# A change to a kernel

A Trainium2 kernel in raw Bass. Each change is traced through the code before it is run; then its result is given, and at the end why.

## The inputs

From the reference program:

~~~python
D_MODEL = 1024
BATCH = 1
SEQ = 128
DEPTH = 2
DEC_BATCH = 1
DEC_SEQ = 256
PAST_LEN = 128
GRID_W = 64
EPS = 1e-6
HEADS_A = 4
DK_A = 128
DV_A = 128
CONV_K = 5
CHUNK_A = 64
HEADS_B = 4
DK_B = 64
DV_B = 128
CHUNK_B = 64
HEADS_C = 8
KV_HEADS_C = 2
HEAD_DIM_C = 64
GROUP_C = HEADS_C // KV_HEADS_C
WINDOW = 128
Q_BLOCK = 128
ROPE_BASE = 10000.0
N_EXPERTS = 16
D_EXPERT = 512
EC_CAPACITY = 2
ADA_CHUNKS = 6
IN_SIZES = (
    HEADS_A * DK_A, HEADS_A * DK_A, HEADS_A * DV_A, HEADS_A * DV_A,
    HEADS_A, HEADS_A, HEADS_A, HEADS_A,
    HEADS_B * DK_B, HEADS_B * DK_B, HEADS_B * DV_B, HEADS_B * DV_B,
    HEADS_B, HEADS_B, HEADS_B, HEADS_B,
    HEADS_C * HEAD_DIM_C, KV_HEADS_C * HEAD_DIM_C, KV_HEADS_C * HEAD_DIM_C,
    D_MODEL, D_MODEL, D_MODEL,
)
N_IN = sum(IN_SIZES)
CONV_CH_A = 2 * HEADS_A * DK_A + HEADS_A * DV_A
kernel_name = "hybrid_diffusion_delta_mlstm_swa_ec_step"
~~~

The reference program's inputs, by name, type and shape:

~~~text
x_prompt: float32 [1, 128, 1024]
x_sample: float32 [1, 256, 1024]
cache_attn_k: float32 [1, 2, 128, 2, 64]
cache_attn_v: float32 [1, 2, 128, 2, 64]
state_delta: float32 [1, 2, 2, 4, 128, 128]
state_mlstm_c: float32 [1, 2, 2, 4, 64, 128]
state_mlstm_n: float32 [1, 2, 2, 4, 64]
state_mlstm_m: float32 [1, 2, 2, 4]
c: float32 [1, 1024]
c_ctx: float32 [1024]
ada_w: float32 [2, 1024, 6144]
ada_b: float32 [2, 6144]
norm1_g: float32 [2, 1024]
norm2_g: float32 [2, 1024]
w_in: float32 [2, 1024, 7456]
conv_qkv_a: float32 [2, 5, 1536]
delta_a_log: float32 [2, 2, 4]
delta_dt_bias: float32 [2, 2, 4]
delta_norm_g: float32 [2, 128]
mlstm_i_bias: float32 [2, 2, 4]
mlstm_f_bias: float32 [2, 2, 4]
mlstm_norm_g: float32 [2, 128]
attn_sink: float32 [2, 8]
w_branch_a: float32 [2, 512, 1024]
w_branch_b: float32 [2, 512, 1024]
w_branch_c: float32 [2, 512, 1024]
w_out: float32 [2, 1024, 1024]
w_router: float32 [2, 1024, 16]
w_expert_gate: float32 [2, 16, 1024, 512]
w_expert_up: float32 [2, 16, 1024, 512]
w_expert_down: float32 [2, 16, 512, 1024]
final_norm_g: float32 [1024]
~~~

## The kernel

This version passes the check below. Parts that the changes do not touch are left out, as marked.

~~~python
from contextlib import ExitStack
import concourse.bass as bass
from concourse import mybir
F32 = mybir.dt.float32
ALU = mybir.AluOpType
ACT = mybir.ActivationFunctionType
AX = mybir.AxisListType.X
D = 1024
KT = D // 128
SEQ, DSEQ, PAST = 128, 256, 128
N = SEQ + DSEQ
TILES = N // 128
GROUPS = ((0, 0, SEQ), (1, SEQ, N))
DEPTH = 2
EPS = 1e-6
# ... lines 16 to 48 left out
    def at(self, l, step):
        return l * self.per + self.base + self.number[step]
    def before(self, l):
        return l * self.per + self.base
    def mark(self, step):
        assert self.steps[self.made % self.per] == step, (self.steps[self.made % self.per], step)
        self.made += 1
        return self.sem
    def looped(self, turns, body):
        self.made += (turns - 1) * body
def const_columns():
# ... lines 60 to 65 left out
    tabs["ones"] = np.ones((128, 128))
# ... lines 67 to 100 left out
    where, cols, at = {}, [], 0
# ... lines 102 to 106 left out
def build_step(nc, args):
# ... lines 108 to 113 left out
    with ExitStack() as ctx:
# ... lines 115 to 118 left out
        PS = ctx.enter_context(nc.psum_tensor("PS", [128, 8, 512], F32))
# ... lines 120 to 132 left out
        arena = sb("arena", 22304)
# ... lines 134 to 139 left out
        def carve(base, at, *shape):
            n = 1
            for s in shape:
                n *= s
            assert at + n <= base.shape[1], (at, n)
            v = base[:, at:at + n]
            if len(shape) == 2:
                v = v.rearrange("p (a b) -> p a b", a=shape[0])
            if len(shape) == 3:
                v = v.rearrange("p (a b c) -> p a b c", a=shape[0], b=shape[1])
            if len(shape) == 4:
                v = v.rearrange("p (a b c d) -> p a b c d", a=shape[0], b=shape[1], c=shape[2])
            return v
        class Place:
            def __init__(self, base, at=0):
                self.base, self.at = base, at
            def __call__(self, *shape):
# ... lines 157 to 159 left out
                v = carve(self.base, self.at, *shape)
# ... lines 161 to 196 left out
        rden = P(H)
        ss4 = P(H)
        logit = P(TILES, NE)
        aff = P(TILES, NE)
        aff_x = P(TILES, NE)
        smx = P(TILES)
        rank = P(TILES, NE)
        rtmp = P(3, NE)
        w_rt = P(KT, NE)
        m_out = P(8)
        A = Place(arena)
        yT = [A(H, N) for _ in range(3)]
        phase0 = A.at
        A = Place(arena, phase0)
        qkvT = A(3 * H, N)
        pads_at = arena[:, A.at:A.at + 4 * PADW]
# ... lines 213 to 225 stand in the diff
        kb_tok = A(TILES, 256)
        v_aug = A(TILES, H, VA)
        ob_s = A(TILES, 512)
        hb_tok = A(TILES, H, 128)
        Cst = A(2, 2, 2, VA)
        T512 = [A(H, 128) for _ in range(8)]
        (G3, g3b, Rm, Em, Pm, PTm, hb_n, sq_b) = T512
        kw = A(H, DKB)
        QCw = A(H, VA)
        num = A(H, VA)
        A = Place(arena, phase0)
        qcT = A(4, N)
        kcT = A(N)
        kv_tok = A(TILES, 256)
        ck_tok = A(128)
# ... lines 241 to 247 left out
        mixT = carve(arena, arena.shape[1] - KT * N, KT, N)
        sig_a = carve(arena, arena.shape[1] - (KT + 1) * N, N)
        A = Place(arena, phase0 + KT * N)
# ... lines 251 to 253 left out
        A = Place(arena, 0)
# ... lines 255 to 260 left out
        rk = carve(arena, e0 + TILES * D + 2 * NE * 128, NE, 128)
        rk_tmp = carve(arena, e0 + TILES * D, NE, 128)
        rk_m = carve(arena, e0 + TILES * D + NE * 128, NE, 128)
        diag = carve(arena, 0, 2, NE, 128)
        ye = carve(arena, e0 + TILES * (D + 2 * NE * SLOT_E), 2, D)
        A = Place(arena, e0)
        silu_g = A(512)
        hid = A(2, 512)
        hidT = A(2, 4, ROWS)
        xs_e = A(2, KT, ROWS)
        x_tok = carve(arena, phase0, TILES, D)
        cond_rows = carve(arena, phase0 + TILES * D, 128)
        y_tok = x_tok
        rng = range
        steps = {
            "ring_used": [("block", i) for i in rng(LAYER_BLOCKS)],
            "pre_pe": ["rows", "x"], "pre_act": ["vec", "x"], "pre_dve": ["clear", "x"],
            "ada_pe": ["vec"] + [s for n in rng(3) for s in [("rows", n, b) for b in rng(4)] + [("tr", n)]],
            "ada_act": ["vec", "rate"] + [("rows", n, b) for n in rng(3) for b in rng(4)], "ada_dve": [("mod", n) for n in rng(3)],
# ... lines 280 to 289 stand in the diff
               + ([("row", b + 1), ("tok", b + 1)] if b + 1 < NB else []) + [("os", b, 0), ("ws", b, 1)]
               + ([("kk", b + 1)] if b + 1 < NB else []) + [("os", b, 1)]],
            "delta_act": [("er", 0), ("dec", 0)]
            + [s for b in rng(NB) for s in [("ltc", b)] + [("wc", b, i, h) for i in rng(5) for h in rng(2)]
               + [("atc", b), ("wtc", b)] + ([("er", b + 1), ("dec", b + 1)] if b + 1 < NB else [])],
            "delta_dve": [("g2", 0), ("d", 0), ("vk", 0), ("qk", 0), ("la", 0)]
            + [s for b in rng(NB) for s in [("x0", b)] + [("x", b, i, h) for i in rng(5) for h in rng(2)] + [("u", b)]
               + ([("g2", b + 1)] if b + 1 < NB else []) + [("vn", b, 0)] + ([("d", b + 1)] if b + 1 < NB else [])
               + [("s", b, 0), ("vn", b, 1)] + ([("vk", b + 1)] if b + 1 < NB else []) + [("s", b, 1)]
               + ([("qk", b + 1), ("la", b + 1)] if b + 1 < NB else [])],
            "delta_pool": [("m", b) for b in rng(NB)],
            "z_pe": [("z", j) for j in (0, 1, 2, 3)] + ["ss"], "z_act": [("z", j) for j in (0, 1, 2, 3)] + ["sq", "root"],
            "z_dve": ["root", ("y", 0)],
            "mp_pe": [("qk", j) for j in rng(4)] + [("kt", t) for t in rng(3)] + [("v", t) for t in rng(3)]
            + [("o", t) for t in rng(3)],
            "mp_act": [("qk", j) for j in rng(4)] + [("o", t) for t in rng(3)],
            "mp_dve": ["ones"] + [("kt", t) for t in rng(3)] + [("v", t) for t in rng(3)],
# ... lines 307 to 312 left out
            + ["root"] + [("yt", t) for t in rng(3)],
# ... lines 314 to 316 left out
            + ["ss"] + [("y", t) for t in rng(3)],
# ... lines 318 to 343 left out
            "ex_act": [(e, s) for e in rng(NE) for s in ("silu", "ht", "d")],
# ... lines 345 to 348 left out
        T = {name: Track(sem(name), s, base(name)) for name, s in steps.items()}
# ... lines 350 to 369 left out
        done = {name: T[name].sem for name in T}
        def at(name, l, step):
            return T[name].at(l, step)
        def at_block(l, eg, i, back=0):
            return at("ring_used", l, ("block", i)) - 3 * back + eg * (3 * E_UNROLL)
        def at_expert(name, l, eg, step, back=0):
# ... lines 376 to 518 left out
        def _(pe):
            mm = nc.tensor.matmul
            ident, ones = K("ident"), K("ones")
# ... lines 522 to 541 left out
            def column_sums(l, which):
                pe.wait_ge(done["nrm_act"], at("nrm_act", l, f"sq{which}"))
                for k in range(KT):
                    ins = mm(PS[:, 5, 0:N], ones, norm_sq[:, k, :], start=k == 0, stop=k == KT - 1)
                ins.then_inc(T["nrm_pe"].mark(f"ss{which}"), 1)
# ... lines 547 to 556 left out
            with pe.Fori(0, DEPTH) as l:
# ... lines 558 to 576 left out
                    ins.then_inc(T["ada_pe"].mark(("tr", n)), 1)
                for b in range(4):
                    blk = ada_block(blk, 0, b, b)
                ada_turn(0, 7)
                pe.wait_ge(done["nrm_act"], at("nrm_act", l, "h0"))
                for t in range(TILES):
                    for k in range(KT):
                        ins = mm(PS[:, 4, 32 * t:32 * t + 32], hT[:, k, 128 * t:128 * t + 128], w_small[:, k, :],
                                 start=k == 0, stop=k == KT - 1)
                ins.then_inc(T["gate_pe"].mark("proj"), 1)
                def conv_channels(blk, j):
                    if j % 4 == 0:
                        landed(l, blk)
                    if j >= 4:
                        pe.wait_ge(done["conv_act"], at("conv_act", l, ("pad", j - 4)))
                    channels(blk, j % 4, PS[:, j % 4, 0:N]).then_inc(T["conv_pe"].mark(("p", j)), 1)
# ... lines 593 to 598 stand in the diff
                for t in range(TILES):
                    for d in range(2):
                        mm(PS[:, 6, 16 * t + 8 * d:16 * t + 8 * d + 8], K(f"tri{d}"), g_lf[:, t, d, :], start=True, stop=True)
                gl = g_lf.rearrange("p t d h -> p (t d h)")
                for n, m in enumerate(("block", "half0", "half1")):
                    ins = mm(PS[:, 6, 48 + 48 * n:96 + 48 * n], K(m), gl, start=True, stop=True)
# ... lines 605 to 615 stand in the diff
                    pe.wait_ge(done["delta_dve"], at("delta_dve", l, ("g2", b)))
                    mm(PS[:, 0, :], ones, G2.rearrange("p h s -> p (h s)"), start=True, stop=True)\
                        .then_inc(T["delta_pe"].mark(("row", b)), 1)
                def delta_tok(b):
                    t = BATCHES[b][0]
                    tok = slice(128 * t, 128 * t + 128)
                    for h in range(H):
                        tr(PS[:, 1, 128 * h:128 * h + 128], qkvT[:, 4 + h, tok])
                        ins = tr(PS[:, 2, 128 * h:128 * h + 128], qkvT[:, 8 + h, tok])
                    ins.then_inc(T["delta_pe"].mark(("tok", b)), 1)
                def delta_kk(b):
                    t = BATCHES[b][0]
                    tok = slice(128 * t, 128 * t + 128)
                    for h in range(H):
                        mm(PS[:, 3, 128 * h:128 * h + 128], qkvT[:, 4 + h, tok], qkvT[:, 4 + h, tok], start=True, stop=True)
                        ins = mm(PS[:, 4, 128 * h:128 * h + 128], qkvT[:, h, tok], qkvT[:, 4 + h, tok], start=True, stop=True)
                    ins.then_inc(T["delta_pe"].mark(("kk", b)), 1)
                def z_channels(j, bank):
                    landed(l, blk)
                    channels(blk, j, PS[:, bank, 0:N]).then_inc(T["z_pe"].mark(("z", j)), 1)
                pe.wait_ge(done["conv_dve"], at("conv_dve", l, ("unit", 7)))
                delta_row(0)
                delta_tok(0)
                delta_kk(0)
                for b, (t, d, g) in enumerate(BATCHES):
                    more = b + 1 < NB
                    if b in EARLY_ADA:
                        blk = ada_block(blk, EARLY_ADA[b][0], 5, EARLY_ADA[b][1])
                        pe.wait_ge(done["ada_act"], at("ada_act", l, ("rows", *EARLY_ADA[b])))
                    if b in EARLY_Z:
                        z_channels(EARLY_Z[b], 5)
                        pe.wait_ge(done["z_act"], at("z_act", l, ("z", EARLY_Z[b])))
                    pe.wait_ge(done["delta_dve"], at("delta_dve", l, ("la", b)))
                    for h in range(H):
                        ins = tr(PS[:, 5, 128 * h:128 * h + 128], Lm[:, h, :])
                    ins.then_inc(T["delta_pe"].mark(("lt", b)), 1)
                    if b in ADA_TURN:
                        ada_turn(ADA_TURN[b], 4)
                    if b in LATE_ADA:
# ... lines 655 to 658 left out
                    for i in range(5):
                        for hf in range(2):
                            pe.wait_ge(done["delta_dve"], at("delta_dve", l, ("x0", b) if i == 0 else ("x", b, i - 1, hf)))
                            for n, h in enumerate(heads_of(hf)):
                                ins = mm(PS[:, 6 - hf, 128 * n:128 * n + 128], Mb[i][:, h, :], X[:, h, :], start=True, stop=True)
                            ins.then_inc(T["delta_pe"].mark(("w", b, i, hf)), 1)
                        for hf in range(2):
                            pe.wait_ge(done["delta_act"], at("delta_act", l, ("wc", b, i, hf)))
                            for n, h in enumerate(heads_of(hf)):
                                mm(PS[:, (7, 0)[hf], 128 * n:128 * n + 128], XT[:, h, :], Wm[:, h, :], start=True, stop=True)
                                ins = mm(PS[:, (7, 0)[hf], 256 + 128 * n:384 + 128 * n], Wm[:, h, :], XT[:, h, :],
# ... lines 670 to 675 left out
                    for h in range(H):
                        mm(PS[:, 1, 128 * h:128 * h + 128], XT[:, h, :], vb[:, h, :], start=True, stop=True)
                        ins = mm(PS[:, 2, 128 * h:128 * h + 128], kbg[:, h, :], XT[:, h, :], start=True, stop=True)
# ... lines 679 to 683 left out
                    for c in range(2):
# ... lines 685 to 697 left out
                        if more and c == 1:
                            if b in LATE_ADA:
                                pe.wait_ge(done["ada_act"], at("ada_act", l, ("rows", *LATE_ADA[b])))
                            if b in LATE_Z:
                                pe.wait_ge(done["z_act"], at("z_act", l, ("z", LATE_Z[b])))
                            if b in ADA_TURN:
                                pe.wait_ge(done["ada_dve"], at("ada_dve", l, ("mod", ADA_TURN[b])))
                            delta_kk(b + 1)
                        pe.wait_ge(done["delta_dve"], at("delta_dve", l, ("vn", b, c)))
                        for h in range(H):
                            mm(PS[:, 6, CH * h:CH * h + CH], S[:, h, :], qd[:, h, ch], start=True, stop=False)
                            mm(PS[:, 6, CH * h:CH * h + CH], vn[ch, h, :], aT[ch, h, ch], start=False, stop=True)
                        for h in range(H):
                            ins = mm(PS[:, 7, 128 * h:128 * h + 128], kd[ch, h, :], vn[ch, h, :], start=True, stop=True)
                        ins.then_inc(T["delta_pe"].mark(("os", b, c)), 1)
                z_channels(3, 4)
                pe.drain().then_inc(used(blk), 1)
                blk += 1
                pe.wait_ge(done["z_act"], at("z_act", l, "sq"))
# ... lines 717 to 727 stand in the diff
                    ins = tokens(blk, t, PS[:, 4 + t % 2, 0:256], 256, 512)
                    ins.then_inc(T["mp_pe"].mark(("kt", t)), 1)
                pe.drain().then_inc(used(blk), 1)
                blk += 1
                landed(l, blk)
                for t in range(TILES):
                    if t == 2:
                        pe.wait_ge(done["mp_dve"], at("mp_dve", l, ("v", 0)))
                    ins = tokens(blk, t, PS[:, 6 + t % 2, :])
                    ins.then_inc(T["mp_pe"].mark(("v", t)), 1)
                pe.drain().then_inc(used(blk), 1)
                blk += 1
                landed(l, blk)
                pe.wait_ge(done["mp_act"], at("mp_act", l, ("qk", 3)))
                for t in range(TILES):
# ... lines 743 to 764 left out
                def mlstm_row(b):
                    pe.wait_ge(done["ml_dve"], at("ml_dve", l, ("g3", b)))
                    mm(PS[:, 0, :], ones, G3.rearrange("p h s -> p (h s)"), start=True, stop=True)\
# ... lines 768 to 949 left out
                for t in range(TILES):
                    pe.wait_ge(done["rt_dve"], at("rt_dve", l, ("diag", t)))
                    for n in range(4):
                        ins = mm(PS[:, 4 * (t % 2) + n, :], ones, diag[:, t % 2, 4 * n:4 * n + 4, :].rearrange("p e s -> p (e s)"),
# ... lines 954 to 962 left out
                        ins.then_inc(T["rt_pe"].mark(("ht", t, u)), 1)
                pe.wait_ge(done["rt_dve"], at("rt_dve", l, "sel"))
                pe.wait_ge(done["rt_act"], at("rt_act", l, ("ht", 2, 1)))
                for j in range(NE // 2):
                    if j >= 2:
                        pe.wait_ge(done["rt_dve"], at("rt_dve", l, ("sg", j - 2)))
                    for t in range(TILES):
                        ins = tr(PS[:, j % 2, 128 * t:128 * t + 128], selG[:, t, 2 * j:2 * j + 2, :].rearrange("p e s -> p (e s)"))
                    ins.then_inc(T["rt_pe"].mark(("sg", j)), 1)
                for k in range(KT):
                    if k >= 2:
                        pe.wait_ge(done["rt_dve"], at("rt_dve", l, ("xs", k - 2)))
                    for t in (1, 2):
                        mm(PS[:, 2 + k % 2, :], h_tok[:, t, 128 * k:128 * k + 128], sel[:, t, :, 0:CAP_S],
                           start=t == 1, stop=t == 2)
# ... lines 978 to 985 stand in the diff
                           selGT[:, ds(eg * (E_UNROLL // 2) + p, 1), :].rearrange("p a n -> p (a n)"),
                           start=True, stop=True).then_inc(T["exc_pe"].mark((p, k)), 1)
                base_blk = blk
                with pe.Fori(0, NE // E_UNROLL) as eg:
                    pe.wait_ge(done["rt_dve"], at("rt_dve", l, ("xs", KT - 1)))
                    pe.wait_ge(done["rt_pool"], at("rt_pool", l, "clear"))
                    for u in range(E_UNROLL):
                        gu = base_blk + 3 * u
                        pe.wait_ge(done["ex_pool"], at_expert("ex_pool", l, eg, (u, "xs")))
                        landed(l, gu, eg * E_UNROLL)
                        landed(l, gu + 1, eg * E_UNROLL)
                        for k in range(KT):
                            for n in range(2):
                                ins = mm(PS[64 * n:64 * n + ROWS, u % 2, :],
                                         xs_e[:, u % 2, k, :],
                                         block_view(gu + n)[:, k, :], start=k == 0, stop=k == KT - 1)
                                if k == KT - 1:
                                    ins.then_inc(used(gu + n), 1)
# ... lines 1004 to 1015 stand in the diff
                        pe.wait_ge(done["ex_act"], at_expert("ex_act", l, eg, (u, "d"), 2))
                        for f in range(4):
                            for n in range(2):
                                ins = mm(PS[64 * n:64 * n + ROWS, 4 + u % 2, :], hidT[:, u % 2, f, :],
                                         block_view(gu + 2, 4)[:, f, 512 * n:512 * n + 512], start=f == 0, stop=f == 3)
                        ins.then_inc(used(gu + 2), 1)
                    pe.wait_ge(done["ex_act"], at_expert("ex_act", l, eg, (E_UNROLL - 1, "d")))
                    pe.wait_ge(done["ex_dve"], at_expert("ex_dve", l, eg, (E_UNROLL - 1, "d")))
                    combine(eg, 1)
                T["ring_used"].looped(NE // E_UNROLL, 3 * E_UNROLL)
                T["ex_pe"].looped(NE // E_UNROLL, E_UNROLL)
                T["exc_pe"].looped(NE // E_UNROLL, E_UNROLL // 2 * KT)
            pe.wait_ge(final_dve, 1)
            for k in range(KT):
                ins = mm(PS[:, 5, 0:N], ones, norm_sq[:, k, :], start=k == 0, stop=k == KT - 1)
# ... lines 1031 to 1038 left out
        def _(act):
# ... lines 1040 to 1051 left out
            def norm(l, which, sh, a):
# ... lines 1053 to 1057 left out
                f(norm_sq, xT, ACT.Square).then_inc(T["nrm_act"].mark(f"sq{which}"), 1)
                act.wait_ge(done["nrm_pe"], at("nrm_pe", l, f"ss{which}"))
                f(rstd[:, :], PS[:, 5, 0:N], ACT.Sqrt, bias=EPS, scale=1.0 / D).then_inc(T["nrm_act"].mark(f"sqrt{which}"), 1)
# ... lines 1061 to 1065 left out
                for k in range(KT):
                    for g, a0, a1 in GROUPS:
                        n = 2 * (KT * which + k) + g
                        ins = f(hT[:, k, a0:a1], hT[:, k, a0:a1], ACT.Identity, bias=mod[:, sh + k, g:g + 1],
                                scale=affine[:, n:n + 1])
# ... lines 1071 to 1079 left out
            with act.Fori(0, DEPTH) as l:
# ... lines 1081 to 1085 left out
                act.wait_ge(done["gate_dve"], at("gate_dve", l, "biased"))
                f(gates[:, :, 0:8], gates[:, :, 0:8], ACT.Exp, scale=-1.0)
                f(soft, soft, ACT.Exp, scale=-1.0)
                act.drain().then_inc(T["gate_act"].mark("exp"), 1)
                f(soft, soft, ACT.Ln, bias=1.0).then_inc(T["gate_act"].mark("ln"), 1)
                act.wait_ge(done["gate_dve"], at("gate_dve", l, "args"))
                f(e_cum, cum[:, :, :, 0:H], ACT.Exp)
                for c in range(2):
                    f(e_chunk[:, c], chunk_tot[:, c, :, :, 0:H], ACT.Exp)
                f(kd_f, kd_f, ACT.Exp).then_inc(T["gate_act"].mark("ecum"), 1)
                for j in range(13):
                    if j < 12:
                        act.wait_ge(done["conv_pe"], at("conv_pe", l, ("p", j)))
                        if j >= 4:
                            act.wait_ge(done["conv_dve"], at("conv_dve", l, ("conv", j - 4)))
                        copy(pads[:, j % 4, 2:2 + SEQ], PS[:, j % 4, 0:SEQ])
                        copy(pads[:, j % 4, 6 + SEQ:6 + N], PS[:, j % 4, SEQ:N]).then_inc(T["conv_act"].mark(("pad", j)), 1)
                    if j:
                        act.wait_ge(done["conv_dve"], at("conv_dve", l, ("conv", j - 1)))
# ... lines 1105 to 1124 stand in the diff
                    f(flat(dec), flat(dec), ACT.Exp, scale=-1.0).then_inc(T["delta_act"].mark(("dec", b)), 1)
                def z_out(j, bank):
                    act.wait_ge(done["z_pe"], at("z_pe", l, ("z", j)))
                    f(silu_z[:, j, :], PS[:, bank, 0:N], ACT.Silu).then_inc(T["z_act"].mark(("z", j)), 1)
                delta_decay(0)
                for b in range(NB):
                    if b in EARLY_ADA:
                        ada_out(*EARLY_ADA[b], 5)
                    if b in EARLY_Z:
                        z_out(EARLY_Z[b], 5)
                    act.wait_ge(done["delta_pe"], at("delta_pe", l, ("lt", b)))
                    copy(flat(LT), PS[:, 5, :]).then_inc(T["delta_act"].mark(("ltc", b)), 1)
                    if b in LATE_ADA:
                        ada_out(*LATE_ADA[b], 3)
                    if b in LATE_Z:
# ... lines 1140 to 1142 left out
                            act.wait_ge(done["delta_pe"], at("delta_pe", l, ("w", b, i, hf)))
                            copy(flat(Wm)[:, 256 * hf:256 * hf + 256], PS[:, 6 - hf, 0:256])\
                                .then_inc(T["delta_act"].mark(("wc", b, i, hf)), 1)
                    act.wait_ge(done["delta_pe"], at("delta_pe", l, ("at", b)))
                    copy(flat(aT), PS[:, 5, :]).then_inc(T["delta_act"].mark(("atc", b)), 1)
                    act.wait_ge(done["delta_pe"], at("delta_pe", l, ("uw", b)))
                    copy(flat(wT), PS[:, 2, :]).then_inc(T["delta_act"].mark(("wtc", b)), 1)
                    if b + 1 < NB:
                        delta_decay(b + 1)
                z_out(3, 4)
                act.wait_ge(done["delta_dve"], at("delta_dve", l, ("s", NB - 1, 1)))
                f(qkvT[:, 4:8, :], yT[0], ACT.Square).then_inc(T["z_act"].mark("sq"), 1)
                act.wait_ge(done["z_pe"], at("z_pe", l, "ss"))
                f(qkvT[:, 4:8, :], PS[:, 4:8, 0:N], ACT.Sqrt, bias=EPS, scale=1.0 / 128).then_inc(T["z_act"].mark("root"), 1)
                for j in range(4):
# ... lines 1158 to 1163 stand in the diff
                def mlstm_exps(b):
                    act.wait_ge(done["ml_dve"], at("ml_dve", l, ("args", b)))
                    f(exps_b[:, b % 2], args_b, ACT.Exp).then_inc(T["ml_act"].mark(("ex", b)), 1)
                    f(flat(Em), flat(Em), ACT.Exp).then_inc(T["ml_act"].mark(("E", b)), 1)
                def gate_of_a(c):
                    act.wait_ge(done["ma_pe"], at("ma_pe", l, ("g", c)))
                    f(sig_a, PS[:, 7, 0:N], ACT.Sigmoid).then_inc(T["ma_act"].mark(("sig", c)), 1)
                mlstm_exps(0)
                gate_of_a(0)
                for b in range(NB):
                    act.wait_ge(done["ml_pe"], at("ml_pe", l, ("pt", b)))
                    copy(flat(PTm), PS[:, 2, :]).then_inc(T["ml_act"].mark(("ptc", b)), 1)
                    if b + 1 < NB:
                        mlstm_exps(b + 1)
                    gate_of_a(b + 1)
                gate_of_a(KT - 1)
                act.wait_ge(done["ml_dve"], at("ml_dve", l, "ss"))
                f(stab[:, 0:12], stab[:, 0:12], ACT.Sqrt, bias=EPS, scale=1.0 / 128).then_inc(T["ml_act"].mark("root"), 1)
# ... lines 1182 to 1185 left out
                for j in range(4):
                    act.wait_ge(done["ap_pe"], at("ap_pe", l, ("q", j)))
                    f(qcT[:, j, :], PS[:, j, 0:N], ACT.Copy, scale=DC ** -0.5).then_inc(T["ap_act"].mark(("q", j)), 1)
# ... lines 1189 to 1192 left out
                def exponentials(u):
                    keys = SEQ if u // 2 == 0 else PAST + DSEQ
                    act.wait_ge(done["at_dve"], at("at_dve", l, ("mx", u)))
                    for j in range(4):
                        f(prob[:, u % 2, j, 0:keys], prob[:, u % 2, j, 0:keys], ACT.Exp, bias=nmax[:, u % 2, j:j + 1],
# ... lines 1198 to 1231 left out
                with act.Fori(0, NE // E_UNROLL) as eg:
                    act.wait_ge(done["rt_pool"], at("rt_pool", l, "clear"))
                    for u in range(E_UNROLL):
                        gu = PLAIN_BLOCKS + 3 * u
                        act.wait_ge(done["ring_used"], at_block(l, eg, gu + 1))
                        f(silu_g[64:64 + ROWS], PS[0:ROWS, u % 2, :], ACT.Silu).then_inc(T["ex_act"].mark((u, "silu")), 1)
# ... lines 1238 to 1245 left out
            f(rstd[:, :], PS[:, 5, 0:N], ACT.Sqrt, bias=EPS, scale=1.0 / D).then_inc(final_act, 1)
# ... lines 1247 to 1252 left out
        def _(v):
            V = nc.vector
            TT, TS, STT, RED = V.tensor_tensor, V.tensor_scalar, V.scalar_tensor_tensor, V.tensor_reduce
# ... lines 1256 to 1258 left out
            def norm(l, which):
                v.wait_ge(done["nrm_act"], at("nrm_act", l, f"sqrt{which}"))
                V.reciprocal(rstd[:, :], rstd[:, :]).then_inc(T["nrm_dve"].mark(f"rstd{which}"), 1)
# ... lines 1262 to 1264 left out
            V.memset(ada_rows[:, :], 0.0)
            V.memset(bias_b[:, 0:8], 0.0).then_inc(T["pre_dve"].mark("clear"), 1)
            v.wait_ge(T["pre_pe"].sem, T["pre_pe"].at(0, "x"))
            V.tensor_copy(xT[:, 4:8, :], PS[:, 4:8, 0:N]).then_inc(T["pre_dve"].mark("x"), 1)
            v.wait_ge(T["pre_act"].sem, T["pre_act"].at(0, "x"))
            v.drain()
            with v.Fori(0, DEPTH) as l:
                V.memset(pads, 0.0)
# ... lines 1273 to 1293 left out
                STT(soft, gates, -1.0, gates, ALU.mult, ALU.max).then_inc(T["gate_dve"].mark("biased"), 1)
# ... lines 1295 to 1303 left out
                V.reciprocal(beta, beta)
# ... lines 1305 to 1307 left out
                ins.then_inc(T["gate_dve"].mark("lf"), 1)
                v.wait_ge(done["gate_pe"], at("gate_pe", l, "cum"))
                V.tensor_copy(cum.rearrange("p t d h -> p (t d h)"), PS[:, 6, 0:48])
                V.tensor_copy(tot.rearrange("p t d h -> p (t d h)"), PS[:, 6, 48:96])
                V.tensor_copy(chunk_tot.rearrange("p c t d h -> p (c t d h)"), PS[:, 6, 96:192])
                v.drain()
                TT(kd_f, tot[:, :, :, 0:H], cum[:, :, :, 0:H], ALU.subtract)
                TT(rcol, gates[:, :, 16:24].rearrange("p t (d h) -> p t d h", d=2), cum[:, :, :, H:2 * H], ALU.subtract)\
                    .then_inc(T["gate_dve"].mark("args"), 1)
                v.wait_ge(done["gate_act"], at("gate_act", l, "ecum"))
                TT(kbg_f, beta.rearrange("p t (d h) -> p t d h", d=2), e_cum, ALU.mult)\
                    .then_inc(T["gate_dve"].mark("done"), 1)
                for j in range(12):
                    v.wait_ge(done["conv_act"], at("conv_act", l, ("pad", j)))
                    if j >= 2:
                        v.wait_ge(done["conv_act"], at("conv_act", l, ("silu", j - 2)))
                    o = acc[:, j % 2, :]
                    for k in range(CONV_K):
                        x = pads[:, j % 4, k:k + PADW - 4]
                        n = 64 + 12 * k + j
                        if k == 0:
                            ins = TS(o, x, vecT[:, n:n + 1], None, ALU.mult)
                        else:
                            ins = STT(o, x, vecT[:, n:n + 1], o, ALU.mult, ALU.add)
# ... lines 1332 to 1342 stand in the diff
                    TT(G2, over(K(f"tri{d}"), 1, H), over(g_lf[:, t, d, 0:H], 2, 128), ALU.mult).then_inc(D_.mark(("g2", b)), 1)
                def delta_d(b):
                    t, d, g = BATCHES[b]
                    v.wait_ge(done["delta_pe"], at("delta_pe", l, ("row", b)))
                    for h in range(H):
                        ins = TS(dec[:, h, :], PS[:, 0, 128 * h:128 * h + 128], cum[:, t, d, h:h + 1], 0.0, ALU.subtract, ALU.max)
                    ins.then_inc(D_.mark(("d", b)), 1)
                def delta_vk(b):
                    t, d, g = BATCHES[b]
                    v.wait_ge(done["delta_pe"], at("delta_pe", l, ("tok", b)))
                    TT(vb, heads(2), over(beta[:, t, 4 * d:4 * d + 4], 2, 128), ALU.mult)
                    TT(kbg, heads(1), over(kbg_f[:, t, d, :], 2, 128), ALU.mult).then_inc(D_.mark(("vk", b)), 1)
                def delta_la(b):
                    t, d, g = BATCHES[b]
                    tok = slice(128 * t, 128 * t + 128)
                    v.wait_ge(done["delta_act"], at("delta_act", l, ("er", b)))
                    TT(qd, qkvT[:, 0:4, tok], er, ALU.mult)
# ... lines 1360 to 1369 left out
                for d in range(2):
                    V.memset(states[:, 0, d], 0.0)
# ... lines 1372 to 1375 left out
                for b, (t, d, g) in enumerate(BATCHES):
                    more = b + 1 < NB
                    v.drain()
                    TT(X, Lm, over(K(f"lev{d}_1"), 1, H), ALU.mult)
                    v.wait_ge(done["delta_act"], at("delta_act", l, ("ltc", b)))
                    TT(XT, LT, over(K(f"lev{1 - d}_1"), 1, H), ALU.mult)
                    v.drain()
                    TT(X, over(K("ident"), 1, H), X, ALU.subtract)
                    TT(XT, over(K("ident"), 1, H), XT, ALU.subtract).then_inc(D_.mark(("x0", b)), 1)
                    for i in range(5):
                        for hf in range(2):
# ... lines 1387 to 1390 left out
                            TT(X[:, two], X[:, two], y[:, 0], ALU.subtract)
                            TT(XT[:, two], XT[:, two], y[:, 1], ALU.subtract).then_inc(D_.mark(("x", b, i, hf)), 1)
                    v.wait_ge(done["delta_pe"], at("delta_pe", l, ("uw", b)))
                    V.tensor_copy(flat(uv), PS[:, 1, :]).then_inc(D_.mark(("u", b)), 1)
# ... lines 1395 to 1401 left out
                    for c in range(2):
# ... lines 1403 to 1415 left out
                        if d == 0:
                            V.tensor_copy(o, po)
# ... lines 1418 to 1423 left out
                v.wait_ge(done["z_act"], at("z_act", l, "root"))
                V.reciprocal(qkvT[:, 4:8, :], qkvT[:, 4:8, :]).then_inc(T["z_dve"].mark("root"), 1)
                TS(yT[0], yT[0], vecT[:, 124:125], None, ALU.mult)
                v.drain()
                TT(yT[0], yT[0], qkvT[:, 4:8, :], ALU.mult)
                v.drain()
                TT(yT[0], yT[0], silu_z, ALU.mult).then_inc(T["z_dve"].mark(("y", 0)), 1)
                v.drain()
                V.memset(v_aug[:, :, :, 128:129], 1.0)
                V.memset(m_state[:, 0], 0.0)
                v.wait_ge(done["delta_pe"], at("delta_pe", l, ("os", NB - 1, 1)))
                v.wait_ge(stored, 16 * 2 + l * (16 * STORES))
                V.memset(Cst[:, 0], 0.0).then_inc(T["mp_dve"].mark("ones"), 1)
# ... lines 1437 to 1439 left out
                for t in range(TILES):
                    v.wait_ge(done["mp_pe"], at("mp_pe", l, ("v", t)))
                    V.tensor_copy(v_aug[:, t, :, 0:128], heads(6 + t % 2)).then_inc(T["mp_dve"].mark(("v", t)), 1)
# ... lines 1443 to 1450 left out
                def front(b):
# ... lines 1452 to 1468 left out
                    for c, mp, mq in ((c0, m0, mm0), (c1, m1, mm1)):
                        ch = slice(CH * c, CH * c + CH)
                        V.tensor_copy(mprev[ch], mp[ch])
                        if c == c1:
                            v.drain()
                        V.tensor_copy(mmx[ch], mq[ch])
# ... lines 1475 to 1492 left out
                for b, (t, d, g) in enumerate(BATCHES):
# ... lines 1494 to 1502 left out
                    for q in range(2):
                        r_ = slice(64 * q, 64 * q + 64)
                        ins = V.tensor_copy(wp[r_], exps[r_, 3:5, :].rearrange("p c (j q) -> p q c j", q=2)[:, q])
# ... lines 1506 to 1535 left out
                    V.reciprocal(rden, rden)
# ... lines 1537 to 1550 left out
                v.drain().then_inc(T["ml_dve"].mark("ss"), 1)
                product_of_a(KT - 1)
                v.wait_ge(done["ml_act"], at("ml_act", l, "root"))
                V.reciprocal(stab[:, 0:12], stab[:, 0:12])
# ... lines 1555 to 1563 left out
                for t in range(TILES):
                    v.wait_ge(done["ap_pe"], at("ap_pe", l, ("kv", t)))
                    V.tensor_copy(kv_tok[:, t, :], PS[:, 5 + t, 0:256]).then_inc(T["ap_dve"].mark(("kv", t)), 1)
# ... lines 1567 to 1575 left out
                def attend_out(u):
# ... lines 1577 to 1581 left out
                    V.reciprocal(r, r)
# ... lines 1583 to 1588 left out
                def maxima(u):
# ... lines 1590 to 1593 left out
                    if t == 0:
                        V.tensor_copy(pr, PS[:, 0:4, 0:keys])
# ... lines 1596 to 1638 left out
                V.reciprocal(smx, smx)
# ... lines 1640 to 1647 left out
                V.tensor_copy(aff_x, PS[:, 7, 64:64 + TILES * NE].rearrange("p (t e) -> p t e", e=NE))\
# ... lines 1649 to 1651 left out
                for t in range(TILES):
# ... lines 1653 to 1664 left out
                    else:
# ... lines 1666 to 1672 left out
                        if t == 1:
                            V.tensor_copy(rank[:, 1, :], rtmp[:, 0, :])
                        else:
                            TT(rank[:, 2, :], rtmp[:, 0, :], rtmp[:, 2, :], ALU.add)
                            TT(rank[:, 1, :], rank[:, 1, :], rtmp[:, 1, :], ALU.add)
                    v.drain()
                    v.drain().then_inc(T["rt_dve"].mark(("rank", t)), 1)
                    if t == 0:
                        own_column(2)
                for t in range(TILES):
                    TT(sel[:, t], over(K("slot_s" if t else "slot_p"), 1, NE), over(rank[:, t, :], 2, SLOT_E), ALU.is_equal)
                v.drain()
                TT(selG.rearrange("p t e s -> p (t e) s"), sel.rearrange("p t e s -> p (t e) s"),
                   over(aff.rearrange("p t e -> p (t e)"), 2, SLOT_E), ALU.mult).then_inc(T["rt_dve"].mark("sel"), 1)
                for j in range(NE // 2):
                    v.wait_ge(done["rt_pe"], at("rt_pe", l, ("sg", j)))
                    V.tensor_copy(selGT[:, j, :], PS[:, j % 2, 0:N]).then_inc(T["rt_dve"].mark(("sg", j)), 1)
                for k in range(KT):
                    v.wait_ge(done["rt_pe"], at("rt_pe", l, ("xs", k)))
# ... lines 1692 to 1699 stand in the diff
                                      ALU.mult, ALU.add)
                        ins.then_inc(T["exc_dve"].mark((p, k)), 1)
                with v.Fori(0, NE // E_UNROLL) as eg:
                    v.wait_ge(done["rt_pool"], at("rt_pool", l, "clear"))
                    for u in range(E_UNROLL):
                        gu = PLAIN_BLOCKS + 3 * u
# ... lines 1706 to 1713 stand in the diff
                    combine(eg, 1)
                    v.drain()
                T["ex_dve"].looped(NE // E_UNROLL, 2 * E_UNROLL)
                T["exc_dve"].looped(NE // E_UNROLL, E_UNROLL // 2 * KT)
                v.drain()
            TT(norm_sq, xT, xT, ALU.mult).then_inc(final_dve, 1)
            v.wait_ge(final_act, 1)
            V.reciprocal(rstd[:, :], rstd[:, :])
            v.drain()
            TT(hT, xT, over(rstd[:, :], 1, KT), ALU.mult)
            v.drain()
            for k in range(KT):
                ins = TS(hT[:, k, :], hT[:, k, :], fin_g[:, k:k + 1], None, ALU.mult)
            ins.then_inc(final_dve, 1)
_INS = ["x_prompt", "x_sample", "cache_attn_k", "cache_attn_v", "state_delta", "state_mlstm_c", "state_mlstm_n",
# ... lines 1729 to 1753 left out
~~~

## The check

Each version is built for the chip and then run in the instruction-level simulator with its race detector on. The run must end, and the outputs must be finite and agree with the reference within bounds. A version can fail by a data race, a semaphore race, a deadlock, NaN or inf, wrong values, a read of memory that it has not written, or a refusal by the build. The simulator fills memory that was never written with NaN and refuses most reads of bytes that still belong to an earlier tile.

## Change 1, to the kernel above

~~~diff
--- before.py
+++ after.py
@@ -213,13 +213,13 @@
         pads = A(4, PADW)
         acc = A(2, PADW - 4)
         states = A(2, 2, H, 128)
+        nrm = carve(arena, A.at, 2, 512)
         S512 = [A(H, 128) for _ in range(15)]
         (G2, dec, dinc, dstr, vb, kbg, kd, Lm, LT, av, aT, X, XT, Wm, qd) = S512
         A = Place(arena, phase0 - 2 * H * N)
         Mb = [A(H, 128) for _ in range(5)]
         er = A(H, 128)
         uv, wT, vn, Sd = Mb[0:4]
-        nrm = acc
         silu_z = carve(pads_at, 0, H, N)
         A = Place(arena, phase0)
         qkbT = A(4, N)
@@ -280,10 +280,10 @@
             "nrm_pe": ["ss0", "ss1"], "nrm_act": ["sq0", "sqrt0", "h0", "sq1", "sqrt1", "h1"],
             "nrm_dve": ["rstd0", "xn0", "rstd1", "xn1"],
             "gate_pe": ["proj", "cum"], "gate_act": ["exp", "ln", "ecum"], "gate_dve": ["biased", "lf", "args", "done"],
-            "conv_pe": [("p", j) for j in rng(12)] + [("ss", j) for j in rng(8)],
-            "conv_act": [s for j in rng(13) for s in ([("pad", j)] if j < 12 else []) + ([("silu", j - 1)] if j else [])]
-            + [("sq", j) for j in rng(8)] + [("root", j) for j in rng(8)],
-            "conv_dve": [("conv", j) for j in rng(12)] + [("unit", j) for j in rng(8)],
+            "conv_pe": [s for j in rng(12) for s in [("p", j)] + [("ss", j - 4)] * (j >= 4)],
+            "conv_act": [s for j in rng(13) for s in [("pad", j)] * (j < 12) + [("silu", j - 1)] * (j > 0)
+                         + [("sq", j - 3)] * (3 <= j < 11) + [("root", j - 4)] * (4 <= j < 12)],
+            "conv_dve": [s for j in rng(12) for s in [("conv", j)] + [("unit", j - 4)] * (j >= 4)],
             "delta_pe": [("row", 0), ("tok", 0), ("kk", 0)]
             + [s for b in rng(NB) for s in [("lt", b)]
                + [(x, b, i, h) for i in rng(5) for x in "wy" for h in rng(2)] + [("at", b), ("uw", b), ("ws", b, 0)]
@@ -593,6 +593,12 @@
                     if j % 4 == 3:
                         pe.drain().then_inc(used(blk), 1)
                     return blk + (j % 4 == 3)
+                def squared_length(j):
+                    pe.wait_ge(done["conv_act"], at("conv_act", l, ("sq", j)))
+                    if j >= 4:
+                        pe.wait_ge(done["conv_act"], at("conv_act", l, ("root", j - 4)))
+                    mm(PS[:, 4 + j % 4, 0:N], ones, (X if j % 2 else XT).rearrange("p h s -> p (h s)")[:, 0:N],
+                       start=True, stop=True).then_inc(T["conv_pe"].mark(("ss", j)), 1)
                 for j in range(3):
                     blk = conv_channels(blk, j)
                 pe.wait_ge(done["gate_dve"], at("gate_dve", l, "lf"))
@@ -605,11 +611,10 @@
                 ins.then_inc(T["gate_pe"].mark("cum"), 1)
                 for j in range(3, 12):
                     blk = conv_channels(blk, j)
-                pe.wait_ge(done["gate_dve"], at("gate_dve", l, "done"))
-                for j in range(8):
-                    pe.wait_ge(done["conv_act"], at("conv_act", l, ("sq", j)))
-                    mm(PS[:, j, 0:N], ones, (X if j % 2 else XT).rearrange("p h s -> p (h s)")[:, 0:N],
-                       start=True, stop=True).then_inc(T["conv_pe"].mark(("ss", j)), 1)
+                    if j == 4:
+                        pe.wait_ge(done["gate_dve"], at("gate_dve", l, "done"))
+                    if j >= 4:
+                        squared_length(j - 4)
                 def heads_of(h):
                     return (2 * h, 2 * h + 1)
                 def delta_row(b):
@@ -717,11 +722,11 @@
                 for h in range(H):
                     ins = mm(PS[:, 4 + h, 0:N], ones, qkvT[:, 4 + h, :], start=True, stop=True)
                 ins.then_inc(T["z_pe"].mark("ss"), 1)
-                pe.wait_ge(done["z_dve"], at("z_dve", l, ("y", 0)))
                 landed(l, blk)
                 for j in range(4):
                     ins = channels(blk, j, PS[:, j, 0:N])
                     ins.then_inc(T["mp_pe"].mark(("qk", j)), 1)
+                pe.wait_ge(done["z_act"], at("z_act", l, "root"))
                 for t in range(TILES):
                     if t == 2:
                         pe.wait_ge(done["mp_dve"], at("mp_dve", l, ("kt", 0)))
@@ -978,8 +983,8 @@
                     ins = mm(PS[:, 4 + k % 2, 0:NE * CAP_P], h_tok[:, 0, 128 * k:128 * k + 128], sel[:, 0, :, CAP_S:ROWS],
                              start=True, stop=True)
                     ins.then_inc(T["rt_pe"].mark(("xs", k)), 1)
-                def combine(eg, p):
-                    for k in range(KT):
+                def combine(eg, p, blocks=range(KT)):
+                    for k in blocks:
                         pe.wait_ge(done["exc_dve"], at_pair("exc_dve", l, eg, p, k) - 2)
                         pe.sem_inc(apart["pe"], 1)
                         mm(PS[:, 6 + k % 2, 0:N], ye[:, p, 128 * k:128 * k + 128],
@@ -1004,12 +1009,15 @@
                         if u == 2:
                             pe.wait_ge(done["ex_act"], at_expert("ex_act", l, eg, (1, "d")))
                             pe.wait_ge(done["ex_dve"], at_expert("ex_dve", l, eg, (1, "d")))
-                            combine(eg, 0)
+                        if u >= 2:
+                            combine(eg, 0, range(4 * u - 8, 4 * u - 6))
                         pe.wait_ge(done["ex_dve"], at_expert("ex_dve", l, eg, (u, "hid")))
                         pe.sem_inc(apart["pe"], 1)
                         for f in range(4):
                             ins = tr(PS[:, 2 + u % 2, ROWS * f:ROWS * f + ROWS], hid[0:ROWS, u % 2, 128 * f:128 * f + 128], ROWS)
                         ins.then_inc(T["ex_pe"].mark((u, "t")), 1)
+                        if u >= 2:
+                            combine(eg, 0, range(4 * u - 6, 4 * u - 4))
                         landed(l, gu + 2, eg * E_UNROLL)
                         pe.wait_ge(done["ex_act"], at_expert("ex_act", l, eg, (u, "ht")))
                         pe.wait_ge(done["ex_dve"], at_expert("ex_dve", l, eg, (u, "d"), 2))
@@ -1105,20 +1113,21 @@
                         f(qkvT[:, j - 1, 0:SEQ], acc[:, (j - 1) % 2, 0:SEQ], ACT.Silu)
                         f(qkvT[:, j - 1, SEQ:N], acc[:, (j - 1) % 2, SEQ + 4:N + 4], ACT.Silu)\
                             .then_inc(T["conv_act"].mark(("silu", j - 1)), 1)
-                act.drain()
-                for j in range(8):
-                    if j >= 2:
-                        act.wait_ge(done["conv_pe"], at("conv_pe", l, ("ss", j - 2)))
-                    f((X if j % 2 else XT).rearrange("p h s -> p (h s)")[:, 0:N], qkvT[:, j, :], ACT.Square)\
-                        .then_inc(T["conv_act"].mark(("sq", j)), 1)
-                for j in range(8):
-                    act.wait_ge(done["conv_pe"], at("conv_pe", l, ("ss", j)))
-                    if j == 0:
-                        act.wait_ge(done["conv_dve"], at("conv_dve", l, ("conv", 11)))
-                    if j >= 2:
-                        act.wait_ge(done["conv_dve"], at("conv_dve", l, ("unit", j - 2)))
-                    s = 128.0 if j < 4 else 1.0
-                    f(nrm[:, j % 2, 0:N], PS[:, j, 0:N], ACT.Sqrt, bias=EPS * s, scale=s).then_inc(T["conv_act"].mark(("root", j)), 1)
+                    act.drain()
+                    if 3 <= j < 11:
+                        i = j - 3
+                        if i >= 2:
+                            act.wait_ge(done["conv_pe"], at("conv_pe", l, ("ss", i - 2)))
+                        f((X if i % 2 else XT).rearrange("p h s -> p (h s)")[:, 0:N], qkvT[:, i, :], ACT.Square)\
+                            .then_inc(T["conv_act"].mark(("sq", i)), 1)
+                    if 4 <= j < 12:
+                        i = j - 4
+                        act.wait_ge(done["conv_pe"], at("conv_pe", l, ("ss", i)))
+                        if i >= 2:
+                            act.wait_ge(done["conv_dve"], at("conv_dve", l, ("unit", i - 2)))
+                        s = 128.0 if i < 4 else 1.0
+                        f(nrm[:, i % 2, 0:N], PS[:, 4 + i % 4, 0:N], ACT.Sqrt, bias=EPS * s, scale=s)\
+                            .then_inc(T["conv_act"].mark(("root", i)), 1)
                 def delta_decay(b):
                     act.wait_ge(done["delta_dve"], at("delta_dve", l, ("d", b)))
                     f(flat(er), PS[:, 0, :], ACT.Exp).then_inc(T["delta_act"].mark(("er", b)), 1)
@@ -1158,6 +1167,7 @@
                     act.wait_ge(done["mp_pe"], at("mp_pe", l, ("qk", j)))
                     f(qkbT[:, j, :], PS[:, j, 0:N], ACT.Copy, scale=1.0 if j < 2 else DKB ** -0.5)\
                         .then_inc(T["mp_act"].mark(("qk", j)), 1)
+                act.wait_ge(done["z_dve"], at("z_dve", l, ("y", 0)))
                 for t in range(TILES):
                     act.wait_ge(done["mp_pe"], at("mp_pe", l, ("o", t)))
                     f(ob_s[:, t, :], PS[:, t, :], ACT.Sigmoid).then_inc(T["mp_act"].mark(("o", t)), 1)
@@ -1332,11 +1342,12 @@
                         if k < CONV_K - 1:
                             v.drain()
                     ins.then_inc(T["conv_dve"].mark(("conv", j)), 1)
-                for j in range(8):
-                    v.wait_ge(done["conv_act"], at("conv_act", l, ("root", j)))
-                    V.reciprocal(nrm[:, j % 2, 0:N], nrm[:, j % 2, 0:N])
-                    v.drain()
-                    TT(qkvT[:, j, :], qkvT[:, j, :], nrm[:, j % 2, 0:N], ALU.mult).then_inc(T["conv_dve"].mark(("unit", j)), 1)
+                    if j >= 4:
+                        i = j - 4
+                        v.wait_ge(done["conv_act"], at("conv_act", l, ("root", i)))
+                        V.reciprocal(nrm[:, i % 2, 0:N], nrm[:, i % 2, 0:N])
+                        v.drain()
+                        TT(qkvT[:, i, :], qkvT[:, i, :], nrm[:, i % 2, 0:N], ALU.mult).then_inc(T["conv_dve"].mark(("unit", i)), 1)
                 D_ = T["delta_dve"]
                 def delta_g2(b):
                     t, d, g = BATCHES[b]
@@ -1692,8 +1703,8 @@
                     V.tensor_copy(xsT[:, k, :, 0:CAP_S], PS[:, 2 + k % 2, :].rearrange("p (e r) -> p e r", e=NE))
                     V.tensor_copy(xsT[:, k, :, CAP_S:ROWS], PS[:, 4 + k % 2, 0:NE * CAP_P].rearrange("p (e r) -> p e r", e=NE))\
                         .then_inc(T["rt_dve"].mark(("xs", k)), 1)
-                def combine(eg, p):
-                    for k in range(KT):
+                def combine(eg, p, blocks=range(KT)):
+                    for k in blocks:
                         v.wait_ge(done["exc_pe"], at_pair("exc_pe", l, eg, p, k))
                         for g, a0, a1 in GROUPS:
                             ins = STT(xT[:, k, a0:a1], PS[:, 6 + k % 2, a0:a1], mod[:, 40 + k, g:g + 1], xT[:, k, a0:a1],
@@ -1706,8 +1717,8 @@
                         v.wait_ge(done["ex_act"], at_expert("ex_act", l, eg, (u, "silu")))
                         TT(hid[0:ROWS, u % 2, :], silu_g[64:64 + ROWS], PS[64:64 + ROWS, u % 2, :], ALU.mult)\
                             .then_inc(T["ex_dve"].mark((u, "hid")), 1)
-                        if u == 2:
-                            combine(eg, 0)
+                        if u >= 2:
+                            combine(eg, 0, range(4 * u - 8, 4 * u - 4))
                         v.wait_ge(done["ring_used"], at_block(l, eg, gu + 2))
                         o = SLOT_E * (u % 2)
                         V.tensor_copy(ye[o:o + ROWS, u // 2, 512:1024], PS[64:64 + ROWS, 4 + u % 2, :]).then_inc(T["ex_dve"].mark((u, "d")), 1)
~~~

### Trace

1. Hunks in order.
- H1: `nrm` moves from `acc` to `carve(arena, A.at, 2, 512)`, the bytes of the first two of `S512` (`G2`, `dec`).
- H2: step lists of `conv_pe`, `conv_act`, `conv_dve` are interleaved.
- H3/H4: PE `squared_length(i)` writes bank `4 + i % 4` inside the conv loop. The `gate_dve done` wait moves to j == 4.
- H5: PE drops the wait on `z_dve ("y", 0)` and adds a wait on `z_act "root"` after the qk matmuls.
- H6/H7: PE `combine(eg, 0)` is split into four pairs of k (banks 6, 7).
- H8: ACT Square and Sqrt move into the loop.
- H9: ACT waits for `("y", 0)` after the `qkbT` copies.
- H10: DVE unit step moves into the conv loop.
- H11/H12: DVE `combine` is split into k 0..3 and 4..7.

2. Mark order against the lists. PE marks p j, then ss j−4 for j ≥ 4. ACT marks pad j, silu j−1, sq j−3 (3 ≤ j < 11), root j−4 (4 ≤ j < 12). DVE marks conv j, then unit j−4. All three match H2. The counts stay 20, 40 and 20, so the assert in `mark` holds.

3. Can the conv waits form a cycle?
- ACT j=3: waits p3 and conv2, marks sq0 with no wait.
- PE j=4: waits pad0, marks p4, waits gate done and sq0, marks ss0.
- ACT j=4: pad4 (p4, conv0), silu3 (conv3), sq1, root0 (ss0).
- DVE j=4: conv4 (pad4, silu2), unit0 (root0).
- ACT j=5: pad5; silu4 needs conv4; sq2 needs ss0; root1 needs ss1, which needs sq1 from j=4.
- ACT j=6: root2 needs unit0, which DVE j=4 made from root0.
- PE j=8: p8 needs pad4; ss4 needs sq4 (ACT j=7) and root0.
- PE j=11: ss7 needs sq7 (ACT j=10) and root3 (ACT j=7).
- ACT j=11: root7 needs ss7 and unit5 (DVE j=9).
- ACT j=12: silu11 needs conv11, which DVE marks before unit7.

Every wait points to an earlier trip, so no cycle exists.

4. Banks 4..7 in the conv phase. Bank 6 was read by the DVE copies of `cum`, which come before `gate_dve done`. That wait now precedes ss0. Bank 4 held the gate projection, which was consumed before `"lf"`. Reuse ss(i) over ss(i−4) waits for root(i−4). Conv matmuls stay in banks 0..3. Bank 7 from `ada_turn(0, 7)` is read in omitted lines; the old ss7 passed the same gate wait, and the reader is not printed.

5. `X`/`XT` as square buffers: sq i overwrites the buffer that ss(i−2) read and waits for it. sq i reads `qkvT[:, i]`, written by silu i two trips earlier, with `act.drain()` between. The DVE unit i write follows root i, which follows ss i and sq i, so the Square has finished reading.

6. `nrm` over `G2`/`dec`. Root i waits for unit i−2 before reusing slot `i % 2`. The first read follows root i, so the bytes are written. The next writer is DVE `delta_g2(0)`, writing `G2` = `nrm[:, 0]`. Unit6 read that slot, and unit7's `v.drain()` lies between. `delta_d(0)` writes `dec` = `nrm[:, 1]` after waiting for `("row", 0)`, which PE issues only after `("unit", 7)`. Both accesses are ordered.

7. The removed block ended with unit7 implying all silus done, through the `act.drain()` after the loop. Does it still? PE waits only `("unit", 7)`, then `delta_tok(0)` reads `qkvT[:, 8 + h, tok]` for h = 0..3, so row 11 with tokens of one tile.
- Unit7 follows root7, marked in ACT trip j=11, after silu10 and a drain. Rows 8..10 are covered.
- Row 11 is written in trip j=12 by `f(qkvT[:, j - 1, ...], ..., ACT.Silu)`, after root7.
- DVE order is conv11, then unit7. ACT order is root7, then silu11.
- PE's other wait, `("g2", 0)` in `delta_row`, is a DVE mark right after unit7 with no printed wait on `conv_act`.

No line orders silu11 before the transpose of row 11. ACT runs two Silus after root7, in a different table set from Sqrt, while DVE runs a reciprocal, a multiply and g2. The write and the read are unordered: a data race in the first layer. If PE wins, it reads stale or unwritten bytes.

8. H5, the dropped `("y", 0)` wait. Offsets from `phase0`, with N = 384:
- `qkbT` is 0..1536, the bytes of `qkvT[:, 0:4]`.
- `kb_tok` is 1536..2304 if it follows directly, inside `qkvT[:, 4:8]` (1536..3072).
- `v_aug` and `ob_s` follow, and `ob_s` reaches `silu_z` at 4608.

ACT writes `qkbT` after its own root. The last readers of `qkvT[:, 0:4]` are in the delta phase, before `("s", NB - 1, 1)`, which ACT awaited. `kb_tok` and `v_aug` are written by DVE after y0 and a `v.drain()`. `ob_s` is written by ACT after the H9 wait. These close.

9. H5, PSUM. The qk matmuls write banks 0..3. PE has already waited `z_act "sq"`, which follows ACT's wait on the last state step and its earlier PSUM copies. The kt matmuls write banks 4, 5 and the v matmuls write 6, 7. ACT's Sqrt reads banks 4:8, and the new `"root"` wait precedes all of them.

10. Split combine. PE ranges are 0..1 and 2..3 at u=2, and 4..5 and 6..7 at u=3, given `E_UNROLL` = 4 (its definition is not printed; `u // 2` into a two-slot `ye` fits). Marks keep the order k = 0..7.
- PE k waits DVE k−2.
- DVE u=2: hid2, then k 0..3. PE issues k0 and k1, waits hid2, transposes, then k2 and k3 after DVE k0 and k1.
- DVE d2 needs PE's down matmuls, which come after k3.
- u=3: k4 waits DVE k2, already done. DVE hid3 precedes k4..7, and PE k6 comes after its hid3 wait.

No cycle arises. Pair 0 reads `ye[:, 0]`, while u=2, 3 write `ye[:, 1]`. The next group's writes to `ye[:, 0]` follow that group's PE matmuls.

11. Weighing. The build sees matching marks, legal operands and no new space. The waits are acyclic. The fault from step 7, silu11 writing `qkvT[:, 11]` against the PE transpose in `delta_tok(0)`, lacks an ordering on every schedule and comes in layer 0. A read of unwritten bytes is possible only if PE wins the timing, so it ranks below. The forecast is a data race report.

Verdict before the run: it fails with a data race (chance of passing: 5 in 100).

### Result

The version failed with a data race.

~~~text
RaceCondition: Single-core race (core 0)
READ(arena) without proper synchronization with prior op WRITE(arena) which is Activation instruction #109, but this READ is only synchronized with Activation instructions through #108.
Prior Instruction I-5146 : ACT Activation wait:S[conv_dve]>=R[Activation_tmp_5130] out=[dt.float32@arena_set+8832:[[22304, 128], [1, 128]]] in=[dt.float32@arena_set+11172:[[22304, 128], [1, 128]], 0, 1, 0] func=ActivationFunctionType.Silu 
Current Instruction I-1280 :  PE Matmult out=[dt.float32@PS_set+1408:[[4096, 128], [1, 128]]] in=[dt.float32@const_set:[[4608, 128], [1, 128]], dt.float32@arena_set+8832:[[22304, 128], [1, 128]]] start_tensor_calc=True stop_tensor_calc=True is_transpose=True tile_size=(128, 128) tile_position=(0, 0)  update:S[delta_pe]++1
~~~

## Trying a fix

Step 7 found this fault. Activation #109, the Silu writing `arena_set+8832`, is `qkvT[:, 11, 0:SEQ]`, since 4608 + 11·384 = 8832. The PE transpose into `PS_set+1408` is `delta_tok(0)` at h = 3; its read is synchronized only through #108. It needs a wait for `("silu", 11)`.

~~~diff
--- before.py
+++ after.py
@@ -640,4 +640,5 @@
                     channels(blk, j, PS[:, bank, 0:N]).then_inc(T["z_pe"].mark(("z", j)), 1)
                 pe.wait_ge(done["conv_dve"], at("conv_dve", l, ("unit", 7)))
+                pe.wait_ge(done["conv_act"], at("conv_act", l, ("silu", 11)))
                 delta_row(0)
                 delta_tok(0)
~~~

`("silu", 11)` is the last mark of `conv_act` in a layer and sits on the second Silu of row 11, behind the first on the same engine. It needs only `("conv", 11)`, so no cycle arises, and the next layer's increments follow this wait through `conv_pe`. No mark or space changes. The remaining risk is a second fault that the race hid, in the moved z waits or the split `combine`; their printed orderings close. Chance of passing: 88 in 100.

The patched version passed the check.

The run confirms that the missing wait was the whole of what the check objected to; the patched version was not run on a chip. The patch cures the fault and keeps every hunk of the change. It gives up the start of `delta_row(0)` ahead of the row 11 Silu, though `delta_row(0)` reads nothing of that row. The moved z waits and the split `combine` passed only together, so neither is proven alone.

## Why change 1 failed

The rule, from the Trainium skill, "Trainium Architecture — The Big Picture": engines run in parallel and are ordered only by semaphores, so on a chip the transpose could read row 11 before it is written (not run). Before the change, all Silus and `act.drain()` preceded every Square and root, so PE's wait on `("unit", 7)` implied `("silu", 11)`.

The trace in hindsight. Step 7 decided it. One sentence is false: step 3 says "Every wait points to an earlier trip", but several waits point into the same trip number of another engine (pad 4 waits for p 4, root 0 for ss 0 and unit 0 for root 0, all at j = 4). Its conclusion, no cycle, holds. Step 10 calls DVE k 2 "already done" when PE reaches k 4 at u=3. No printed line shows that; the wait is safe from a cycle because DVE k 2 needs nothing that PE issues at u=3. Among the steps resting on left-out lines: 4 (readers of banks 4 and 7), 6 and 7 (the DVE lines around the call `delta_g2(0)`), 8 (the value of `VA` and the DVE writes of `kb_tok`), 10 (`E_UNROLL` = 4). The message settles step 7's doubt: nothing unseen ordered the read after that Silu. The patched version keeps every hunk and passed, which supports the conclusions of steps 4, 8 and 10 for the simulator, though no run tested one alone.

To carry over. When sequential phases are interleaved into one loop, recheck each later wait on the last step of the last phase: list every write it used to imply and test whether a producer, such as an extra final trip of another engine's loop, now comes after the awaited mark.
